# A change to a kernel

A Trainium2 kernel in Tile. Each change is traced through the code before it is run; then its result is given, and at the end why.

## The inputs

From the reference program:

~~~python
D_MODEL = 2048
BATCH = 1
SEQ = 512
DEPTH = 1
N_BRANCH = 4
BRANCH_WIDTH = D_MODEL // 4
LRU_WIDTH = BRANCH_WIDTH
LRU_BLOCKS = 8
LRU_BLOCK_DIM = LRU_WIDTH // LRU_BLOCKS
LRU_CONV = 4
LRU_C = 8.0
POOL_WIDTH = BRANCH_WIDTH
POOL_WINDOWS = (2, 4, 8, 16)
POOL_GROUPS = 4
POOL_GROUP_DIM = POOL_WIDTH // POOL_GROUPS
SCONV_WIDTH = BRANCH_WIDTH
SCONV_K = 3
ATTN_HEADS = 8
HEAD_DIM = BRANCH_WIDTH // ATTN_HEADS
ATTN_WIDTH = ATTN_HEADS * HEAD_DIM
Q_BLOCK = 128
D_FF = 4 * D_MODEL
EPS = 1e-6
IN_SIZES = (LRU_WIDTH, POOL_WIDTH, 3 * SCONV_WIDTH, 3 * ATTN_WIDTH, ATTN_HEADS, N_BRANCH * D_MODEL)
N_IN = sum(IN_SIZES)
kernel_name = "hybrid_gated_parallel_mixers"
_drawn_inputs = setup_inputs
def setup_inputs(seed: int = 0) -> dict:
    key = jax.random.key(seed)
    ks = jax.random.split(key, 24)
    L, D, W = DEPTH, D_MODEL, BRANCH_WIDTH
    nrm = lambda k, shape, fan: jax.random.normal(k, shape, jnp.float32) * (fan ** -0.5)
    u = jax.random.uniform(ks[9], (L, LRU_WIDTH), jnp.float32, 0.9, 0.999)
    a0 = u ** (1.0 / LRU_C)
    return {
        "x": jax.random.normal(ks[0], (BATCH, SEQ, D), jnp.float32),
        "norm_mix_g": 1.0 + 0.1 * jax.random.normal(ks[1], (L, D), jnp.float32),
        "w_in": nrm(ks[2], (L, D, N_IN), D),
        "lru_conv_w": nrm(ks[3], (L, LRU_CONV, LRU_WIDTH), LRU_CONV),
        "lru_conv_b": 0.02 * jax.random.normal(ks[4], (L, LRU_WIDTH), jnp.float32),
        "lru_wr": nrm(ks[5], (L, LRU_BLOCKS, LRU_BLOCK_DIM, LRU_BLOCK_DIM), LRU_BLOCK_DIM),
        "lru_br": 0.02 * jax.random.normal(ks[6], (L, LRU_WIDTH), jnp.float32),
        "lru_wi": nrm(ks[7], (L, LRU_BLOCKS, LRU_BLOCK_DIM, LRU_BLOCK_DIM), LRU_BLOCK_DIM),
        "lru_bi": 0.02 * jax.random.normal(ks[8], (L, LRU_WIDTH), jnp.float32),
        "lru_lambda": jnp.log(a0) - jnp.log1p(-a0),
        "pool_w": nrm(ks[10], (L, POOL_GROUPS, POOL_GROUP_DIM, POOL_GROUP_DIM), POOL_GROUP_DIM),
        "pool_scale": 1.0 + 0.1 * jax.random.normal(ks[11], (L, POOL_WIDTH), jnp.float32),
        "sconv_w": nrm(ks[12], (L, SCONV_K, SCONV_WIDTH), SCONV_K),
        "q_norm_g": 1.0 + 0.1 * jax.random.normal(ks[13], (L, HEAD_DIM), jnp.float32),
        "k_norm_g": 1.0 + 0.1 * jax.random.normal(ks[14], (L, HEAD_DIM), jnp.float32),
        "forget_b": jax.random.uniform(ks[15], (L, ATTN_HEADS), jnp.float32, 1.0, 5.0),
        "w_branch": nrm(ks[16], (L, N_BRANCH, W, D), W),
        "w_out": nrm(ks[17], (L, D, D), D),
        "norm_mlp_g": 1.0 + 0.1 * jax.random.normal(ks[18], (L, D), jnp.float32),
        "w_mlp_up": nrm(ks[19], (L, D, D_FF), D),
        "w_mlp_down": nrm(ks[20], (L, D_FF, D), D_FF),
    }
def setup_inputs(seed=0):
    import zlib
    import numpy as np
    out = dict(_drawn_inputs(seed))
    spreads = {}
    factors = {'lru_br': 45.046, 'lru_bi': 31.647, 'q_norm_g': 4.929, 'k_norm_g': 5.051}
    for name, (base, spread) in spreads.items():
        noise = np.random.default_rng([zlib.crc32(name.encode()), seed]).standard_normal(out[name].shape)
        drawn = base * np.exp(spread * noise) if base else spread * noise
        out[name] = __import__('jax').numpy.asarray(drawn.astype(out[name].dtype))
    for name, factor in factors.items():
        out[name] = (out[name] * factor).astype(out[name].dtype)
    return out
~~~

## The kernel

This version passes the check below. Parts that the changes do not touch are left out, as marked.

~~~python
import numpy as np
import concourse.bacc as bacc
import concourse.bass as bass
import concourse.tile as tile
from concourse import mybir
from concourse.bass_utils import run_bass_kernel_spmd
F32 = mybir.dt.float32
F32R = mybir.dt.float32r
AF = mybir.ActivationFunctionType
ALU = mybir.AluOpType
AX = mybir.AxisListType
PSUM = bass.MemoryType.PSUM
P = 128
S = 512
D = 2048
KT = D // P
TT = S // P
FF = 4 * D
# ... lines 19 to 21 left out
VW = 260
# ... lines 23 to 25 left out
_COLS = {}
# ... lines 27 to 71 left out
UP = FF // (2 * P)
PLAN = plan()
ROWS = {i: n for n, i in enumerate(i for i, c in enumerate(PLAN) if c[0] != "v")}
ROW = {PLAN[i]: n for i, n in ROWS.items()}
MAIN = 1 + max(i for i, c in enumerate(PLAN) if c[0] == "r")
def body(nc, tc, ctx, dram):
    pool = ctx.enter_context(tc.tile_pool(name="sb", bufs=1))
    psum = ctx.enter_context(tc.tile_pool(name="ps", bufs=1, space=PSUM))
    hbm = ctx.enter_context(tc.tile_pool(name="hbm", bufs=1, space=bass.MemoryType.DRAM))
    V, A, G, T = nc.vector, nc.scalar, nc.gpsimd, nc.tensor
    def const(name, shape, dt=F32):
        return pool.tile(shape, dt, name=name, tag=f"c_{name}", bufs=1)
    def opened(name, side):
        cm = tc.tile_pool(name=name, bufs=1, side=side, reuse_waits="tile")
        return cm, cm.__enter__()
    def closed(*pools):
        for cm, _ in pools:
            cm.__exit__(None, None, None)
    BUFS = {"a": 32, "y": 20, "k": 8, "m": 16, "g": 4, "s": 8}
    stage = {"g": pool}
# ... lines 92 to 95 left out
    stage.update(m=mpool[1], y=ypool[1], k=kpool[1], a=apool[1])
    def t512(tag, name, dt=F32, rows=P):
        return stage[tag].tile([rows, S], dt, name=name, tag=tag, bufs=BUFS[tag])
    def bank(name, tag="mm"):
        return psum.tile([P, 512], F32, name=name, tag=tag, bufs=4)
    def f(x):
        return x.bitcast(F32)
    weights = []
    def load(i):
        kind, _, c, h = PLAN[i]
        n, src = (4 * VW, dram["wv"][4 * h + c]) if kind == "v" else (1024, dram["w"][ROWS[i]])
        raw = pool.tile([P, n], F32, name=f"wr{i}", tag="raw", bufs=4)
        hi = pool.tile([P, n], F32R, name=f"wh{i}", tag="wh", bufs=3)
        lo = pool.tile([P, n], F32R, name=f"wl{i}", tag="wl", bufs=3)
        weights.append((hi, lo))
        return raw, hi, lo, src
    def fill(raw, hi, lo, src, sl=slice(None)):
        raw, hi, lo, src = (p[:, sl] for p in (raw, hi, lo, src))
        nc.sync.dma_start(raw, src)
        A.copy(hi, raw)
        V.tensor_tensor(out=lo, in0=raw, in1=f(hi), op=ALU.subtract)
# ... lines 117 to 126 left out
    clock = [0.0]
    chains = []
    def mm(out, w, x, start, stop, more=False):
# ... lines 130 to 136 left out
    def mm3(out, w, x, first=True, last=True, more=False):
        n = x[0].shape[-1]
        mm(out[:, :n], w[0], x[0], first, False, more)
        mm(out[:, :n], w[0], x[1], False, False, more)
        mm(out[:, :n], w[1], x[0], False, last, more)
# ... lines 142 to 147 left out
    def chain(steps):
        c = [steps, None]
        chains.append(c)
        advance(c)
        return c
# ... lines 153 to 157 left out
        while c in chains:
            clock[0] = max(clock[0], c[1])
            poll()
    def split(src, tag, name, scale=None):
        hi = t512(tag, f"{name}h", F32R)
        lo = t512(tag, f"{name}l", F32R)
        if scale is None:
            A.copy(hi, src)
            V.tensor_tensor(out=lo, in0=src, in1=f(hi), op=ALU.subtract)
        else:
            A.mul(hi, src, scale)
            V.scalar_tensor_tensor(out=lo, in0=src, scalar=scale, in1=f(hi), op0=ALU.mult, op1=ALU.subtract)
        return hi, lo
    def add_square(acc, src, tag, name, eng):
        sq = acc if name.endswith("_0") else t512(tag, f"sq{name}")
        A.activation(sq, src, AF.Square)
        if sq is not acc:
            eng.tensor_tensor(out=acc, in0=acc, in1=sq, op=ALU.add)
# ... lines 176 to 181 left out
    def pc(name, i=0, rows=P):
        c = _COLS[name][0] + i
        return par[:rows, c : c + 1]
    xg = []
    acc = t512("y", "acc1")
    pq, pk = bank("pq0", "aux"), bank("pk0", "aux")
    w0 = {}
    for k in range(KT):
        h, r = divmod(k, 8)
        if r == 0:
            w0 = {c: load(2 * h + e) for e, c in enumerate((XQ, XK))}
        raw = t512("m", f"xr{k}")
        for c in (XQ, XK):
            if r % 4 == 0:
                fill(*w0[c], slice(r * P, (r + 4) * P))
            if c == XQ and k == 0:
                nc.sync.dma_start(gm, dram["par"][:, :KT])
            if c == XQ:
                nc.sync.dma_start(raw, dram["xT"][k])
        xg.append(split(raw, "a", f"x{k}", gm[:, k : k + 1]))
        for c, ps in ((XQ, pq), (XK, pk)):
            mm3(ps, [p[:, r * P : (r + 1) * P] for p in w0[c][1:3]], xg[k], k == 0, k == KT - 1)
        add_square(acc, raw, "y", f"1_{k}", G)
# ... lines 205 to 207 left out
    for t_, n_ in ((ident, "ident"), (par, "par"), (rcnt, "rcnt")):
        nc.sync.dma_start(t_, dram[n_])
    eblk = const("eblk", [P, P], F32R)
    et = t512("y", "eblkf")[:, :P]
    V.memset(et, 0.0)
    for b in range(2):
        V.memset(et[64 * b : 64 * b + 64, 64 * b : 64 * b + 64], 1.0 / 64)
    V.tensor_copy(eblk, et)
    def recip(out, x):
        n = x.shape[-1]
        for h in (slice(0, n // 2), slice(n // 2, n)):
            V.reciprocal(out[:, h], x[:, h])
    def inv_sqrt(y, ms, v, s):
        A.activation(s, ms, AF.Sqrt)
        recip(y, s)
        V.tensor_tensor(out=v, in0=ms, in1=y, op=ALU.mult)
# ... lines 224 to 231 stand in the diff
        y, v, s = (const(f"{name}{c}", [P, TT]) for c in "yvs")
        V.tensor_scalar(v, b[:, :TT], 1.0 / D, EPS, ALU.mult, ALU.add)
        inv_sqrt(y, v, v, s)
        dg = []
# ... lines 236 to 242 stand in the diff
        rb = pool.tile([P, S], F32, name=f"{name}b", tag="rb", bufs=1)
        A.copy(rb, b)
        out.extend((y, rb))
    def cols(matrix, c, x, name):
        ps = bank(name)
        for h in range(2):
            hi, lo = chunk(("a", matrix, c, h))
            for k in range(8):
                w = (hi[:, k * P : (k + 1) * P], lo[:, k * P : (k + 1) * P])
                mm3(ps, w, x[8 * h + k], h == 0 and k == 0, h == 1 and k == 7)
                poll()
        return ps
    def rows(matrix, row, m, x, name):
        hi, lo = chunk(("r", matrix, row, 2 * m * P))
        for e in range(2):
            ps = bank(f"{name}_{m}{e}")
            for k in range(4):
                sl = slice((4 * e + k) * P, (4 * e + k + 1) * P)
                mm3(ps, (hi[:, sl], lo[:, sl]), x[k], k == 0, k == 3)
                poll()
            yield e, ps
    def proj(c, name, given=None, tag="y"):
        ps = given or cols("in", c, xg, f"p{name}")
        o = t512(tag, name)
        V.tensor_tensor(out=o, in0=ps, in1=n1[1], op=ALU.mult)
        return o
    qg8 = const("qg8", [P, 1])
    V.tensor_scalar(qg8, pc("qg"), 0.125, None, ALU.mult)
    def qk_norm(src, g, name):
        sq = t512("y", f"{name}sq")
        A.activation(sq, src, AF.Square)
        hi, lo = split(sq, "y", f"{name}q")
        yield 10
        ms = bank(f"{name}ms", "aux")
        mm(ms, eblk, hi, True, False)
        mm(ms, eblk, lo, False, True)
        v, s = t512("y", f"{name}v"), t512("y", f"{name}s")
        V.tensor_scalar(v, ms, EPS, None, ALU.add)
        inv_sqrt(sq, v, v, s)
        V.scalar_tensor_tensor(out=src, in0=src, scalar=g, in1=sq, op0=ALU.mult, op1=ALU.mult)
# ... lines 283 to 286 left out
        A.activation(w, az, AF.Sigmoid, scale=-1.0)
# ... lines 288 to 290 left out
        V.tensor_tensor(out=w, in0=w, in1=az, op=ALU.mult)
        V.tensor_tensor(out=w2, in0=w, in1=w, op=ALU.mult)
# ... lines 293 to 295 left out
        V.scalar_tensor_tensor(out=q, in0=q, scalar=1.0, in1=w, op0=ALU.add, op1=ALU.mult)
        return q
    def values(half):
        banks = [bank(f"pv{half}{t}", "aux" if half and t == 3 else "mm") for t in range(TT)]
        for c in range(4):
            w = chunk(("v", "in", c, half))
            for t in range(TT):
                for j in range(4):
                    k = 4 * c + j
                    xs = [p[:, t * P : (t + 1) * P] for p in xg[k]]
# ... lines 306 to 319 left out
        V.tensor_tensor(out=z, in0=z, in1=fb, op=ALU.add)
        fq = log1p_exp_neg_abs(z, lambda n: t512("y", n)[:, : TT * 8], "f")
        V.tensor_scalar(z, z, -1.0, 0.0, ALU.mult, ALU.max)
        V.scalar_tensor_tensor(out=z, in0=fq, scalar=2.0, in1=z, op0=ALU.mult, op1=ALU.add)
# ... lines 324 to 363 left out
            st = pool.tile([P, 4], F32, name=f"st{h}{t}", tag="st", bufs=6)
# ... lines 365 to 404 left out
    first = []
# ... lines 406 to 424 left out
    V.scalar_tensor_tensor(out=sp4, in0=lq, scalar=2.0, in1=sp4, op0=ALU.mult, op1=ALU.add)
# ... lines 426 to 437 left out
    def lru(c, x):
# ... lines 439 to 441 left out
        gates = []
        for n_, bias in (("wr", "br"), ("wi", "bi")):
            ps = bank(f"p{n_}{c}", "aux")
# ... lines 445 to 449 left out
        A.activation(s, s, AF.Tanh, scale=sp4[:, c : c + 1])
# ... lines 451 to 453 left out
        V.tensor_tensor(out=gi, in0=gi, in1=u, op=ALU.mult)
        V.tensor_tensor(out=gi, in0=gi, in1=rec, op=ALU.mult)
        a = u
        V.tensor_tensor(out=a, in0=s, in1=rec, op=ALU.mult)
        V.tensor_scalar(a, a, -2.0, 1.0, ALU.mult, ALU.add)
        A.activation(s, s, AF.Sqrt, scale=4.0)
        V.tensor_tensor(out=s, in0=s, in1=gi, op=ALU.mult)
# ... lines 461 to 463 left out
    def pooling(g, x):
# ... lines 465 to 471 left out
        V.tensor_tensor(out=cur[:, : win - 1], in0=cur[:, : win - 1], in1=rcnt[:, : win - 1], op=ALU.mult)
        V.tensor_scalar(cur[:, win - 1 :], cur[:, win - 1 :], 1.0 / win, None, ALU.mult)
        V.tensor_tensor(out=cur, in0=cur, in1=x, op=ALU.subtract)
        yield 13
        ps = bank(f"ppw{g}", "aux")
# ... lines 477 to 492 left out
        V.tensor_tensor(out=gc, in0=gc, in1=xx, op=ALU.mult)
        conv(gc, lambda k: pc("sconv", 4 * k + c), 3, xx)
        gb = proj(XB + c * P, f"gb{c}", tag="k")
        V.tensor_tensor(out=gb, in0=gb, in1=xx, op=ALU.mult)
# ... lines 497 to 502 left out
    H = 256
    ORDER = (1, 6, 7, 4, 5, 2, 3)
    AT = {1: 0, 5: 1, 2: 2, 3: 3, 6: 4, 7: 5, 4: 6}
    right = {}
    lz = []
    class Phase:
        def __init__(self, kind, a, b, ks):
            self.kind, self.a, self.b, self.ks = kind, a, b, ks
            self.w = len(ks) * P
            self.raws, self.sums = {}, {}
        def chunk(self, e, h, block):
            a, b = self.a, self.b
            if self.kind == "g":
                return ROW["a", "in", XG + b * D + (a + 8 * e) * P, h], block
            if self.kind == "u":
                return ROW["a", "up", (a + 32 * e) * P, h], block
            return ROW["a", "down", (a % 8 + 8 * e) * P, 4 * h + block // 8], block % 8
        def quarter(self, q):
            two = self.w <= 512
            key = q // 2 if two else q
            if key not in self.raws:
                t = pool.tile([P, 1024], F32, name=f"wq{self.kind}{self.a}_{self.b}_{q}", tag="raw", bufs=4)
                self.raws[key] = t
                for n, qq in enumerate((2 * key, 2 * key + 1) if two else (q,)):
                    e, h = QUARTERS[qq]
                    src = [self.chunk(e, h, b) for b, _ in self.ks]
                    at = 0
                    while at < len(src):
                        m = 1
                        while at + m < len(src) and src[at + m] == (src[at][0], src[at][1] + m):
                            m += 1
                        row, c = src[at]
                        dst = slice(512 * n + at * P, 512 * n + (at + m) * P)
                        nc.sync.dma_start(t[:, dst], dram["w"][row][:, c * P : (c + m) * P])
                        at += m
            o = 512 * (q % 2) if two else 0
            return self.raws[key][:, o : o + self.w]
        def room(self, n):
            two = self.w <= 512
            if n == 1 or not two:
# ... lines 543 to 595 stand in the diff
    def window(n, m):
        return [(J % UP, ("d", J)) for J in range(n, m)]
    def duo(kind, pairs, parts):
# ... lines 599 to 617 stand in the diff
    down_first = duo("d", [(0, 0), (1, 0)], [[window(0, 4), window(1, 4)], [window(4, 8), window(4, 9)]])
    down_pairs = [whole("d", n, 0, window(n, n + 8)) for n in range(2, UP)]
    def token_sums(t):
        b11, b12, b21, b22, t2, t3, t4 = (t[:, q * H : (q + 1) * H] for q in range(7))
        V.tensor_tensor(out=t3, in0=b22, in1=b12, op=ALU.subtract)
        V.tensor_tensor(out=b12, in0=b12, in1=b11, op=ALU.subtract)
# ... lines 624 to 685 stand in the diff
        for part in range(2):
            if part:
                between()
            for x in range(2):
                phase = phases[part][x]
# ... lines 691 to 712 stand in the diff
    rb1 = n1[1]
    closed(apool)
    for j in (4, 5):
        spools[j] = opened(f"s{j}", "right")
    for k in range(4):
        if k == 2:
            for c in list(chains):
                finish(c)
# ... lines 721 to 728 stand in the diff
            yh, yl, yr = (
                spools[j][1].tile([P, 7 * H], F32R, name=f"y2{n}", tag=n, bufs=1)
                for j, n in ((4, "sh4"), (4, "sl4"), (5, "sh5"))
            )
            y2 = []
            for q, y in enumerate(ys[2]):
                hi, lo = (yr[:, :S], yr[:, S : 2 * S]) if q == 3 else (t[:, q * S : (q + 1) * S] for t in (yh, yl))
                A.copy(hi, y)
                V.tensor_tensor(out=lo, in0=y, in1=f(hi), op=ALU.subtract)
# ... lines 738 to 750 stand in the diff
                    V.scalar_tensor_tensor(
                        out=t[:, sl], in0=x[:, sl], scalar=gm[:, j + 8 * e : j + 8 * e + 1], in1=rb1,
# ... lines 753 to 759 stand in the diff
                t = t512("g", f"b{k}{n}")
# ... lines 761 to 938 stand in the diff
    out = np.empty((len(ROWS), P, 1024), np.float32)
    for i, n in ROWS.items():
        c = PLAN[i]
        if c[0] == "a":
            _, m, col, h = c
            b = mats[m][h * 1024 : (h + 1) * 1024, col : col + P].reshape(8, P, P).transpose(1, 0, 2)
        else:
            _, m, row, col = c
            b = mats[m][row : row + W, col : col + 2 * P].reshape(4, P, 2, P).transpose(1, 2, 0, 3)
        out[n] = b.reshape(P, 1024)
    return out
def _block_diagonal(w):
    out = np.zeros((P, 4, P), np.float32)
# ... lines 952 to 955 left out
def kernel(**inputs):
    from contextlib import ExitStack
    a = {k: np.asarray(v)[0] for k, v in inputs.items()}
    par = np.zeros((P, NPAR), np.float32)
    def put(name, v):
        lo, hi = _COLS[name]
        par[: v.shape[0], lo:hi] = v
    chan = lambda v: v.reshape(-1, P).T
    put("g_mix", chan(a["norm_mix_g"]))
    put("g_mlp", chan(a["norm_mlp_g"]))
    put("lconv", chan(a["lru_conv_w"]))
    put("lconv_b", chan(a["lru_conv_b"]))
    put("br", chan(a["lru_br"]))
    put("bi", chan(a["lru_bi"]))
    put("lam", chan(a["lru_lambda"]))
    put("pscale", chan(a["pool_scale"]))
    put("sconv", chan(a["sconv_w"]))
    put("qg", np.tile(a["q_norm_g"], 2)[:, None])
    put("kg", np.tile(a["k_norm_g"], 2)[:, None])
    put("fb", np.tile(a["forget_b"], (P, TT)))
    arrays = {
        "xT": np.ascontiguousarray(a["x"].T.reshape(KT, P, S)),
# ... lines 978 to 990 left out
    dram = {
        n: nc.dram_tensor(f"in_{n}", v.shape, F32, kind="ExternalInput").ap() for n, v in arrays.items()
    }
    dram["out"] = nc.dram_tensor("out_y", (KT, P, S), F32, kind="ExternalOutput").ap()
    with tile.TileContext(nc) as tc, ExitStack() as ctx:
        ctx.enter_context(tc.manual_schedule(engines={mybir.EngineType.PE}))
# ... lines 997 to 999 left out
~~~

## The check

Each version is built for the chip and then run in the instruction-level simulator with its race detector on. The run must end, and the outputs must be finite and agree with the reference within bounds. A version can fail by a data race, a semaphore race, a deadlock, NaN or inf, wrong values, a read of memory that it has not written, or a refusal by the build. The simulator fills memory that was never written with NaN and refuses most reads of bytes that still belong to an earlier tile. Tile gives a tile its slot at its first write; tiles of one tag take their slots in the order in which the code first writes them, while other ready work may be reordered; a deadlock over slots is found when the kernel is built. The race detector takes semaphore waits and drains, with what follows from them, as order. Queue order serves between TensorE's matmuls and transposes, except in the row-tile case below; on another engine it does not order a compute instruction's write after an earlier compute instruction's read, whatever the distance. It also counts as data races, when nothing orders them, two engines on one PSUM bank and 32-partition quadrant, reads included; two matmuls from different row tiles of one tiling mode into one bank and quadrant; and two Pool instructions in which different Q7 cores both read or both write the same 16 partitions, the cores being counted from each operand's start partition. A wait on an engine's compute instruction covers its earlier compute instructions. Most reads of SBUF or PSUM bytes last written under another tensor's name are refused, padding included.

## Change 1, to the kernel above

~~~diff
--- before.py
+++ after.py
@@ -224,8 +224,8 @@
         V.tensor_tensor(out=v, in0=v, in1=y, op=ALU.mult)
         V.tensor_scalar(v, v, -0.5, 1.5, ALU.mult, ALU.add)
         V.tensor_tensor(out=y, in0=y, in1=v, op=ALU.mult)
-    def token_scale(acc, name, out):
-        yield 3
+    def token_scale(acc, name, out, waits=(3, 6)):
+        yield waits[0]
         b = bank(f"{name}p", "aux")
         for t in range(TT):
             mm(b[:, t : t + 1], acc[:, t * P : (t + 1) * P], ones[:, :1], True, True)
@@ -236,7 +236,7 @@
         for t in range(TT):
             dg.append(pool.tile([P, P], F32, name=f"{name}d{t}", tag="diag", bufs=4))
             V.tensor_scalar(dg[t], ident, y[:, t : t + 1], None, ALU.mult)
-        yield 6
+        yield waits[1]
         b = bank(f"{name}q", "aux")
         for t in range(TT):
             mm(b[:, t * P : (t + 1) * P], ones, dg[t], True, True)
@@ -543,53 +543,114 @@
                 self.z = lz[0][1].tile([P, 1024], F32, name=f"z{self.kind}{self.a}_{n}", tag="z", bufs=2)
             o = 512 * (n - 1) if two else 0
             return self.z[:, o : o + self.w]
+        def sums_of(self, i):
+            a11, a21, a22, a12 = (lambda q=q: self.quarter(q) for q in range(4))
+            sums = self.sums
+            def tt(out, x, y, op):
+                spend(self.w)
+                V.tensor_tensor(out=out, in0=x, in1=y, op=op)
+            def s1():
+                x, y = a21(), a22()
+                sums[1] = self.room(1)
+                tt(sums[1], x, y, ALU.add)
+            def s2():
+                x = a11()
+                sums[2] = self.room(2)
+                tt(sums[2], sums[1], x, ALU.subtract)
+            return {
+                1: [s1], 6: [s2], 7: [lambda: tt(a21(), a11(), a21(), ALU.subtract)],
+                3: [lambda: tt(sums[2], a12(), sums[2], ALU.subtract)],
+            }.get(i, [])
         def source(self, i):
-            a11, a21, a22, a12 = (lambda q=q: self.quarter(q) for q in range(4))
-            add = lambda out, x, y, op: V.tensor_tensor(out=out, in0=x, in1=y, op=op)
-            sums = self.sums
-            if i in (1, 2, 4):
-                return {1: a11, 2: a12, 4: a22}[i]()
-            if i == 6:
-                sums[1], x, y = self.room(1), a21(), a22()
-                add(sums[1], x, y, ALU.add)
-                sums[2] = self.room(2)
-                add(sums[2], sums[1], a11(), ALU.subtract)
-                return sums[2]
-            if i == 7:
-                add(a21(), a11(), a21(), ALU.subtract)
-                return a21()
-            if i == 5:
-                return sums[1]
-            add(sums[2], a12(), sums[2], ALU.subtract)
-            return sums[2]
+            if i in (5, 6, 3):
+                return self.sums[1 if i == 5 else 2]
+            return self.quarter({1: 0, 7: 1, 4: 2, 2: 3}[i])
         def groups(self):
             return ((1, 6), (7, 4), (5, 2), (3,)) if self.w <= 512 else tuple((i,) for i in ORDER)
-        def left(self, group):
-            hi, lo = (
-                pool.tile([P, 1024], F32R, name=f"u{q}{self.kind}{self.a}_{group[0]}", tag=f"w{q}", bufs=3)
-                for q in "hl"
+    class Item:
+        def __init__(self, phase, group):
+            self.phase, self.group = phase, group
+            self.name = f"{phase.kind}{phase.a}_{group[0]}"
+        def sums(self):
+            return [s for i in self.group for s in self.phase.sums_of(i)]
+        def cast(self):
+            self.hi, self.lo = (
+                pool.tile([P, 1024], F32R, name=f"u{q}{self.name}", tag=f"w{q}", bufs=3) for q in "hl"
             )
-            out = {}
-            for n, i in enumerate(group):
-                src = self.source(i)
-                sl = slice(512 * n, 512 * n + self.w)
-                A.copy(hi[:, sl], src)
-                V.tensor_tensor(out=lo[:, sl], in0=src, in1=f(hi[:, sl]), op=ALU.subtract)
-                out[i] = (hi[:, sl], lo[:, sl])
-            return out
-    stream = []
-    made = []
+            self.left = {}
+            for n, i in enumerate(self.group):
+                sl = slice(512 * n, 512 * n + self.phase.w)
+                A.copy(self.hi[:, sl], self.phase.source(i))
+                self.left[i] = (self.hi[:, sl], self.lo[:, sl])
+        def sub(self):
+            for i, (hi, lo) in self.left.items():
+                spend(self.phase.w)
+                V.tensor_tensor(out=lo, in0=self.phase.source(i), in1=f(hi), op=ALU.subtract)
+    class OutItem:
+        def __init__(self, c, h):
+            self.c, self.h = c, h
+        def sums(self):
+            return []
+        def cast(self):
+            c, h = self.c, self.h
+            self.raw = pool.tile([P, 1024], F32, name=f"wo{c}_{h}", tag="raw", bufs=4)
+            self.left = [pool.tile([P, 1024], F32R, name=f"wo{q}{c}_{h}", tag=f"w{q}", bufs=3) for q in "hl"]
+            nc.sync.dma_start(self.raw, dram["w"][ROW["a", "out", c * P, h]])
+            A.copy(self.left[0], self.raw)
+        def sub(self):
+            spend(1024)
+            V.tensor_tensor(out=self.left[1], in0=self.raw, in1=f(self.left[0]), op=ALU.subtract)
+    items = []
+    did = {"sums": 0, "cast": 0, "sub": 0}
     taken = [0]
+    later = []
+    pending = []
+    busy = [0.0]
+    def spend(n):
+        busy[0] += (0.06 + n / 960) / 1.09
+    def ensure(what, n):
+        n = min(n, len(items) - 1)
+        if what != "sums" and did[what] <= n:
+            ensure({"cast": "sums", "sub": "cast"}[what], n)
+        while did[what] <= n:
+            item = items[did[what]]
+            did[what] += 1
+            if what == "sums":
+                for s in item.sums():
+                    s()
+            else:
+                getattr(item, what)()
     def grow(n):
-        while len(made) < min(n, len(stream)):
-            made.append(stream[len(made)]())
-    def take(n=1):
-        i = taken[0]
-        taken[0] += n
-        grow(max(i + 3, i + n))
-        return made[i : i + n]
+        ensure("sub", n - 1)
+    def wait_for(fn, n=0, after=0.0):
+        later.append((clock[0] + after, n, fn))
+    def pop():
+        _, n, fn = later.pop(0)
+        spend(n) if n else None
+        fn()
+    def settle():
+        while pending:
+            pending.pop(0)()
+    def flush(until=lambda: False):
+        settle()
+        while later and not until():
+            pop()
+    def step(products):
+        n = taken[0]
+        taken[0] += 1
+        busy[0] = max(busy[0], clock[0])
+        ensure("cast", n + 2)
+        settle()
+        if did["sums"] <= n + 3 < len(items) and items[n + 3].sums():
+            ensure("sums", n + 3)
+        elif later and later[0][0] <= clock[0] + 1:
+            pop()
+        ensure("sub", n + 2)
+        pending.extend(products(items[n]))
+        while later and later[0][0] <= clock[0] and busy[0] + later[0][1] / 1000 <= clock[0]:
+            pop()
     def planned(phase):
-        stream.extend(lambda group=group: phase.left(group) for group in phase.groups())
+        items.extend(Item(phase, group) for group in phase.groups())
         return phase
     def eight(kind):
         return [(j, (kind, j)) for j in range(8)]
@@ -599,19 +660,12 @@
         return [[planned(Phase(kind, *pair, part)) for pair, part in zip(pairs, ps)] for ps in parts]
     def whole(kind, a, b, ks):
         return planned(Phase(kind, a, b, ks))
-    def out_chunk(c, h):
-        def make():
-            raw = pool.tile([P, 1024], F32, name=f"wo{c}_{h}", tag="raw", bufs=4)
-            hi, lo = (pool.tile([P, 1024], F32R, name=f"wo{q}{c}_{h}", tag=f"w{q}", bufs=3) for q in "hl")
-            fill(raw, hi, lo, dram["w"][ROW["a", "out", c * P, h]])
-            return hi, lo
-        return make
     GATES = [(j, k) for j in range(8) for k in range(4)]
     gate_pairs = [whole("g", *jk, eight("g")) for jk in GATES[:-2]]
     gate_last = duo("g", GATES[-2:], [[eight("g")[:4]] * 2, [eight("g")[4:]] * 2])
     for n in range(7):
-        stream.extend(out_chunk(c, h) for c in (n, n + 8) for h in range(2))
-    stream.extend(out_chunk(c, h) for h in range(2) for c in (7, 15))
+        items.extend(OutItem(c, h) for c in (n, n + 8) for h in range(2))
+    items.extend(OutItem(c, h) for h in range(2) for c in (7, 15))
     up_first = duo("u", [(0, 0), (1, 0)], [[eight("u")[:4]] * 2, [eight("u")[4:]] * 2])
     up_pairs = [whole("u", n, 0, eight("u")) for n in range(2, UP - 2)]
     up_last = duo("u", [(UP - 2, 0), (UP - 1, 0)], [[eight("u")[:4]] * 2, [eight("u")[4:]] * 2])
@@ -624,62 +678,66 @@
         V.tensor_tensor(out=t2, in0=b22, in1=b12, op=ALU.subtract)
         V.tensor_tensor(out=t4, in0=b21, in1=t2, op=ALU.subtract)
     spools = {}
-    def in_parts(key, src):
+    place = {}
+    def slot_of(key):
         kind, j = key
-        slot = j if kind == "g" else (j + 4) % 8
-        hi, lo = (
-            spools[slot][1].tile([P, 7 * H], F32R, name=f"s{q}{kind}{j}", tag=f"s{q}{slot}", bufs=1) for q in "hl"
-        )
-        A.copy(hi, src)
-        V.tensor_tensor(out=lo, in0=src, in1=f(hi), op=ALU.subtract)
-        right[key] = (hi, lo)
-    st3 = []
-    def wide(name, own=False):
-        where, tag, bufs = (st1, "st1", 1) if own else (st3[-1], "st3", 3)
-        return where[1].tile([P, 7 * H], F32, name=name, tag=tag, bufs=bufs)
-    def half_wide(name):
-        return st3[-1][1].tile([P, S], F32, name=name, tag="u", bufs=1)
-    def staged(src, name, own=False):
-        t = wide(name, own)
-        G.dma_start(t, src)
-        return t
-    def product(phase, i, left, ps, first, last, more, only=None):
-        ks = list(enumerate(phase.ks))
-        for n, (_, key) in ks if only is None else ks[only : only + 1]:
+        if kind == "g":
+            return j
+        if kind == "u" or j < 8:
+            return (j + 4) % 8
+        return {8: 4, 9: 5, 10: 8}[j] if j < 11 else slot_of((kind, j - 9))
+    def parts_of(key, src):
+        def first():
+            slot = slot_of(key)
+            hi, lo = (
+                spools[slot][1].tile([P, 7 * H], F32R, name=f"s{q}{key[0]}{key[1]}", tag=f"s{q}{slot}", bufs=1)
+                for q in "hl"
+            )
+            place[key] = (hi, lo)
+            A.copy(hi, src)
+        def second():
+            hi, lo = place[key]
+            V.tensor_tensor(out=lo, in0=src, in1=f(hi), op=ALU.subtract)
+            right[key] = (hi, lo)
+        return first, second
+    def in_parts(key, src, after=0.0):
+        first, second = parts_of(key, src)
+        wait_for(first, 0, after)
+        wait_for(second, 7 * H, after)
+    def wide(name, where, tag, bufs, cols=7 * H):
+        return where[1].tile([P, cols], F32, name=name, tag=tag, bufs=bufs)
+    def half_wide(name, where):
+        return wide(name, where, "u", 1, S)
+    def product(phase, i, left, ps, first, last, more):
+        for n, (_, key) in enumerate(phase.ks):
+            if key not in right:
+                flush(lambda: key in right)
             wk = [t[:, n * P : (n + 1) * P] for t in left[i]]
             xk = [t[:, AT[i] * H : (AT[i] + 1) * H] for t in right[key]]
-            mm3(ps, wk, xk, first and n == 0, last and n == len(ks) - 1, more)
+            mm3(ps, wk, xk, first and n == 0, last and n == len(phase.ks) - 1, more)
             poll()
     def blocks(out, u):
         return [out[:, q * H : (q + 1) * H] for q in range(4)] + [u[:, :H], u[:, H:]]
     def add(out, ps, x):
+        spend(H)
         V.tensor_tensor(out=out, in0=ps, in1=x, op=ALU.add)
     turn = [0]
-    def run_pair(phase, out, u, head=False):
+    def run_pair(phase, out, u):
         tag = ("mm", "aux")[turn[0] % 2]
         turn[0] += 1
         ps = {c: bank(f"p{phase.kind}{c}", tag)[:, :H] for c in "abcd"}
         at = {1: "a", 2: "a", 6: "b", 4: "b", 7: "c", 5: "d", 3: "d"}
         c11, c12, c21, c22, u2, u3 = blocks(out, u)
-        def result(i):
+        def products(item):
+            (i,) = item.group
             p = ps[at[i]]
+            product(phase, i, item.left, p, i not in (2, 3), True, i in (2, 3))
             if i in (1, 2):
-                A.copy(c11, p)
-            else:
-                add(*{6: (u2, p, c11), 7: (u3, p, u2), 4: (c21, p, u3), 5: (c22, p, u3), 3: (c12, p, u2)}[i])
-        order = list(ORDER)
-        if head:
-            lefts = take(2)
-            for n in range(len(phase.ks)):
-                for i, left in zip(order[:2], lefts):
-                    product(phase, i, left, ps[at[i]], True, True, False, n)
-            for i in order[:2]:
-                result(i)
-            order = order[2:]
-        for i in order:
-            (left,) = take()
-            product(phase, i, left, ps[at[i]], i not in (2, 3), True, i in (2, 3))
-            result(i)
+                return [lambda: A.copy(c11, p)]
+            args = {6: (u2, p, c11), 7: (u3, p, u2), 4: (c21, p, u3), 5: (c22, p, u3), 3: (c12, p, u2)}[i]
+            return [lambda: add(*args)]
+        for _ in ORDER:
+            step(products)
     def run_duo(phases, outs, between, after):
         turn[0] += 2
         ps = {i: bank(f"p{phases[0][0].kind}{i}", "mm" if n < 4 else "aux") for n, i in enumerate(ORDER)}
@@ -691,22 +749,24 @@
                 if part:
                     out, u = outs[x]()
                     c11, c12, c21, c22, u2, u3 = blocks(out, u)
-                for group in phase.groups():
-                    (left,) = take()
-                    for i in group:
+                def products(item):
+                    then = []
+                    for i in item.group:
                         p = ps[i][:, x * H : (x + 1) * H]
-                        product(phase, i, left, p, part == 0 and x == 0, part == 1 and x == 1, True)
+                        product(phase, i, item.left, p, part == 0 and x == 0, part == 1 and x == 1, True)
                         if part == 0:
                             continue
                         if i == 1:
-                            A.copy(c11, p)
-                        elif i == 5:
-                            add(c22, p, u3)
-                            add(c12, p, u2)
+                            then.append(lambda p=p: A.copy(c11, p))
                         else:
-                            add(*{
-                                6: (u2, p, c11), 7: (u3, p, u2), 4: (c21, p, u3), 2: (c11, p, c11), 3: (c12, p, c12),
-                            }[i])
+                            for args in {
+                                6: [(u2, p, c11)], 7: [(u3, p, u2)], 4: [(c21, p, u3)], 2: [(c11, p, c11)],
+                                5: [(c22, p, u3), (c12, p, u2)], 3: [(c12, p, c12)],
+                            }[i]:
+                                then.append(lambda args=args: add(*args))
+                    return then
+                for _ in phase.groups():
+                    step(products)
                 if part:
                     after[x](out)
     bkd = [[hbm.tile([P, 2 * S], F32, name=f"bk{k}{j}", tag=f"bk{k}{j}") for j in range(8)] for k in range(4)]
@@ -721,8 +781,10 @@
             closed(kpool, ypool, mpool)
             lz.append(opened("left_sums", "left"))
             st1 = opened("st1", "left")
+            ppool = opened("pp", "left")
             yspool = opened("ys", "left")
-            stage["s"] = yspool[1]
+            stage.update(s=yspool[1], p=ppool[1])
+            BUFS["p"] = 2
             for j in (6, 7, 0, 1, 2, 3):
                 spools[j] = opened(f"s{j}", "right")
         if k == 1:
@@ -738,13 +800,20 @@
                 y2.append((hi, lo))
         if k == 3:
             yk = y3
+            p, ip = t512("p", "p"), t512("p", "ip")
+            A.activation(p, rb1, AF.Square)
+            V.tensor_scalar(p, p, 1.0, None, ALU.add)
+            A.activation(ip, p, AF.Sqrt)
+            recip(p, rb1)
+            V.tensor_tensor(out=ip, in0=ip, in1=p, op=ALU.mult)
+            recip(p, ip)
         elif k < 2:
             yk = ys[0] if k == 0 else [split(y, "y", f"y{k}{q}") for q, y in enumerate(ys[k])]
         else:
             yk, y3 = y2, [split(y, "s", f"y3{q}") for q, y in enumerate(ys[3])]
             for j in (6, 7, 0, 1, 2, 3, 4, 5):
-                x = lz[0][1].tile([P, 1024], F32, name=f"x_{j}", tag="z", bufs=2)
-                t = wide(f"xs{j}", True)
+                x = wide(f"x_{j}", lz[0], "z", 2, 1024)
+                t = wide(f"xs{j}", st1, "st1", 1)
                 for e in range(2):
                     sl = slice(e * S, (e + 1) * S)
                     G.dma_start(x[:, sl], dram["xT"][j + 8 * e])
@@ -753,7 +822,8 @@
                         op0=ALU.mult, op1=ALU.mult,
                     )
                 token_sums(t)
-                in_parts(("g", j), t)
+                for part in parts_of(("g", j), t):
+                    part()
         for j in range(8):
             for e, ps in rows(f"branch{k}", 0, j, yk, f"pb{k}"):
                 n = 2 * j + e
@@ -761,178 +831,241 @@
                 A.copy(t, ps)
                 A.dma_start(bkd[k][n % 8][:, n // 8 * S : (n // 8 + 1) * S], t)
     closed(yspool)
-    st3.append(opened("st3", "left"))
+    ctx.enter_context(tc.manual_schedule(engines={mybir.EngineType.DVE, mybir.EngineType.Activation}))
     R = slice(0, 4 * H)
     md = {(q, n): hbm.tile([P, S], F32R, name=f"md{q}{n}", tag=f"md{q}{n}") for q in "hl" for n in range(KT)}
     mg = {}
-    merged = [None]
-    def gate_tiles(j, k):
+    gpool = opened("gates", "left")
+    gate_b = []
+    def next_b(n):
+        if n < len(GATES):
+            j, k = GATES[n]
+            b = wide(f"b{k}_{j}", gpool, "b", 1, 1024)
+            G.dma_start(b, bkd[k][j])
+            gate_b.append(b)
+    def merge(n, g):
+        j, k = GATES[n]
         if k == 0:
-            merged[0] = wide(f"mg{j}", True)
-        b = wide(f"b{k}_{j}")
-        G.dma_start(b[:, R], bkd[k][j])
-        return b
-    def merge(j, k, g, b):
+            merged[0] = wide(f"mg{j}", st1, "st1", 1)
         m = merged[0][:, R]
-        A.activation(g[:, R], g[:, R], AF.Sigmoid)
-        if k == 0:
-            V.tensor_tensor(out=m, in0=g[:, R], in1=b[:, R], op=ALU.mult)
-            return
-        V.tensor_tensor(out=g[:, R], in0=g[:, R], in1=b[:, R], op=ALU.mult)
-        V.tensor_tensor(out=m, in0=m, in1=g[:, R], op=ALU.add)
+        while len(gate_b) <= n:
+            pop()
+        b = gate_b[n]
+        def first():
+            V.tensor_tensor(out=m if k == 0 else g, in0=g, in1=b, op=ALU.mult)
+            next_b(n + 1)
+        wait_for(lambda: A.activation(g, g, AF.Sigmoid))
+        wait_for(first, 1024)
+        if k:
+            wait_for(lambda: V.tensor_tensor(out=m, in0=m, in1=g, op=ALU.add), 1024)
         if k == 3 and j < 7:
             for e in range(2):
-                n = j + 8 * e
-                for q, t in zip("hl", split(merged[0][:, e * S : (e + 1) * S], "g", f"ms{n}")):
-                    G.dma_start(md[q, n], t)
-    for phase, (j, k) in zip(gate_pairs, GATES):
-        b = gate_tiles(j, k)
-        g = wide(f"g{k}_{j}")
-        run_pair(phase, g, half_wide(f"u{k}_{j}"))
-        merge(j, k, g, b)
+                q = j + 8 * e
+                src = m[:, e * S : (e + 1) * S]
+                hi, lo = (t512("g", f"ms{q}{c}", F32R) for c in "hl")
+                def low(src=src, hi=hi, lo=lo, q=q):
+                    V.tensor_tensor(out=lo, in0=src, in1=f(hi), op=ALU.subtract)
+                    G.dma_start(md["h", q], hi)
+                    G.dma_start(md["l", q], lo)
+                wait_for(lambda src=src, hi=hi: A.copy(hi, src))
+                wait_for(low, S)
+    merged = [None]
+    next_b(0)
+    def gate_tiles(n):
+        j, k = GATES[n]
+        return wide(f"g{k}_{j}", gpool, "r", 2, 1024), half_wide(f"u{k}_{j}", gpool)
+    for n, phase in enumerate(gate_pairs):
+        g, u = gate_tiles(n)
+        run_pair(phase, g, u)
+        merge(n, g)
     mgpool = []
     def load_merged():
         closed(*(spools[j] for j in (3, 2, 1, 0)))
         mgpool.append(opened("merged", "right"))
         stage["a"] = mgpool[0][1]
         BUFS["a"] = 28
-        for n in [j + 8 * e for e in range(2) for j in range(7)]:
+        for n in (*range(7), *range(8, 15)):
             mg[n] = [t512("a", f"mg{q}{n}", F32R) for q in "hl"]
             for q, t in zip("hl", mg[n]):
                 G.dma_start(t, md[q, n])
-    gate_b = {}
-    def last_gate(x):
-        j, k = GATES[x - 2]
-        def tiles():
-            gate_b[x] = gate_tiles(j, k)
-            return wide(f"g{k}_{j}"), half_wide(f"u{k}_{j}")
-        return tiles, lambda g: merge(j, k, g, gate_b[x])
-    run_duo(gate_last, [last_gate(x)[0] for x in range(2)], load_merged, [last_gate(x)[1] for x in range(2)])
-    closed(st3.pop())
+    run_duo(
+        gate_last, [lambda n=n: gate_tiles(n) for n in (30, 31)], load_merged,
+        [lambda g, n=n: merge(n, g) for n in (30, 31)],
+    )
+    flush()
+    closed(gpool)
     opool = opened("out", "left")
     stage.update(r=opool[1], q=opool[1])
-    BUFS.update(r=4, q=4)
+    BUFS.update(r=3, q=4)
     for e in range(2):
         hi, lo = (t512("q", f"mg{q}{7 + 8 * e}", F32R) for q in "hl")
         src = merged[0][:, e * S : (e + 1) * S]
         A.copy(hi, src)
         V.tensor_tensor(out=lo, in0=src, in1=f(hi), op=ALU.subtract)
         mg[7 + 8 * e] = (hi, lo)
-    p, ip = t512("g", "p"), t512("g", "ip")
-    A.activation(p, rb1, AF.Square)
-    V.tensor_scalar(p, p, 1.0, None, ALU.add)
-    A.activation(ip, p, AF.Sqrt)
-    recip(p, rb1)
-    V.tensor_tensor(out=ip, in0=ip, in1=p, op=ALU.mult)
-    recip(p, ip)
     acc = t512("g", "acc2")
     x1d = [hbm.tile([P, 2 * S], F32, name=f"x1d{n}", tag=f"x1d{n}") for n in range(8)]
     zd = {
         k: [hbm.tile([P, 7 * H], F32, name=f"z{k}{j}", tag=f"z{k}{j}") for j in range(n)]
         for k, n in (("u", 8), ("d", UP))
     }
+    factors = {}
+    def add_in(out, a, b):
+        V.tensor_tensor(out=out, in0=a, in1=b, op=ALU.add)
     def residual(n, ps):
+        j, e = n % 8, n // 8
         r = t512("r", f"x1_{n}")
         G.dma_start(r, dram["xT"][n])
-        V.tensor_tensor(out=r, in0=ps, in1=r, op=ALU.add)
-        G.dma_start(x1d[n % 8][:, n // 8 * S : (n // 8 + 1) * S], r)
-        add_square(acc, r, "g", f"2_{n}", V)
-        return r
-    def next_factors(j, rs):
-        if j % 2:
-            o = wide(f"x2_{j}", True)
-        else:
-            o = opool[1].tile([P, 7 * H], F32, name=f"x2_{j}", tag="o", bufs=1)
-        for e, r in enumerate(rs):
+        def first():
+            spend(S)
+            add_in(r, ps, r)
+            G.dma_start(x1d[j][:, e * S : (e + 1) * S], r)
+        if e == 0:
+            factors[j] = wide(f"x2_{j}", *((st1, "st1", 1) if j % 2 else (opool, "o", 1)))
+        o = factors[j]
+        def square():
+            sq = acc if n == 0 else t512("g", f"sq{n}")
+            A.activation(sq, r, AF.Square)
+            if n:
+                wait_for(lambda: add_in(acc, acc, sq), S)
+        def scaled():
             V.scalar_tensor_tensor(
-                out=o[:, e * S : (e + 1) * S], in0=r, scalar=pc("g_mlp", j + 8 * e), in1=p, op0=ALU.mult, op1=ALU.mult,
+                out=o[:, e * S : (e + 1) * S], in0=r, scalar=pc("g_mlp", n), in1=p, op0=ALU.mult, op1=ALU.mult,
             )
-        token_sums(o)
-        if j < 4:
-            in_parts(("u", j), o)
-        elif j < 7:
-            G.dma_start(zd["u"][j], o)
-        return o
-    KS = (*range(7), *range(8, 15), 7, 15)
+            if e:
+                wait_for(sums, 4 * 300)
+        def sums():
+            token_sums(o)
+            if j < 4:
+                in_parts(("u", j), o)
+            elif j < 7:
+                G.dma_start(zd["u"][j], o)
+        wait_for(scaled, S)
+        wait_for(square)
+        return [first]
     for j in range(7):
-        rs = []
         for n in (j, j + 8):
             ps = bank(f"pw{n}")
-            w = take(2)
-            for k in KS:
-                wk = [t[:, k % 8 * P : (k % 8 + 1) * P] for t in w[k // 8]]
-                mm3(ps, wk, mg[k], k == KS[0], k == KS[-1])
-            rs.append(residual(n, ps))
-        next_factors(j, rs)
+            before = None
+            for h in range(2):
+                def products(item):
+                    ks = [8 * h + k for k in range(8)]
+                    ws = {h: item.left}
+                    if n == 0:
+                        ks = [*range(7)] if h == 0 else [*range(8, 15), 7, 15]
+                        ws[0] = before or item.left
+                    for k in ks:
+                        wk = [t[:, k % 8 * P : (k % 8 + 1) * P] for t in ws[k // 8]]
+                        mm3(ps, wk, mg[k], k == 0, h == 1 and k == ks[-1])
+                    return residual(n, ps) if h else []
+                step(products)
+                before = items[taken[0] - 1].left
     last = {n: bank(f"pw{n}") for n in (7, 15)}
     for h in range(2):
-        w = take(2)
-        for k in range(8):
-            for (n, ps), wn in zip(last.items(), w):
-                wk = [t[:, k * P : (k + 1) * P] for t in wn]
-                mm3(ps, wk, mg[8 * h + k], h == 0 and k == 0, h == 1 and k == 7)
-    o = next_factors(7, [residual(n, ps) for n, ps in last.items()])
+        def products(item):
+            other = items[taken[0]].left
+            for k in range(8):
+                for (n, ps), w in zip(last.items(), (item.left, other)):
+                    wk = [t[:, k * P : (k + 1) * P] for t in w]
+                    mm3(ps, wk, mg[8 * h + k], h == 0 and k == 0, h == 1 and k == 7)
+            return []
+        step(products)
+        step(lambda item: [r for n, ps in last.items() for r in residual(n, ps)] if h else [])
+    flush()
+    up_scale = t512("g", "ups")
+    A.copy(up_scale, ip)
     closed(mgpool[0])
     for j in range(4):
         spools[j] = opened(f"t{j}", "right")
-    in_parts(("u", 7), o)
-    closed(opool)
-    st3.append(opened("st3b", "left"))
-    for j in range(4, 7):
-        in_parts(("u", j), staged(zd["u"][j], f"stu{j}"))
+    in_parts(("u", 7), factors[7])
+    closed(opool, ppool)
+    upool = opened("up", "left")
     n2 = []
-    scale = chain(token_scale(acc, "r2", n2))
+    scale = chain(token_scale(acc, "r2", n2, (6, 12)))
+    def bring(keys, wheres, gap):
+        loaded = {}
+        def load(n):
+            if n < len(keys):
+                kind, j = keys[n]
+                loaded[n] = wide(f"st{kind}{j}", *wheres[n % len(wheres)])
+                G.dma_start(loaded[n], zd[kind][j % UP])
+        def parts(n):
+            if n == len(keys):
+                return
+            first, second = parts_of(keys[n], loaded[n])
+            def then():
+                second()
+                load(n + len(wheres))
+                parts(n + 1)
+            after = gap(n) if n >= len(wheres) else 0
+            wait_for(first, 0, after)
+            wait_for(then, 7 * H, after)
+        for n in range(len(wheres)):
+            load(n)
+        return lambda: parts(0)
+    ST1, ST = (st1, "st1", 1), (upool, "s", 1)
+    bring([("u", 4)], [ST], None)()
+    wait_for(lambda: bring([("u", 5), ("u", 6)], [ST1, ST], None)())
     def up_tiles(n):
-        return wide(f"h{n}"), half_wide(f"uu{n}")
+        return wide(f"h{n}", upool, "o", 2), half_wide(f"uu{n}", upool)
     def hidden(n, o):
         if n == 0:
             finish(scale)
-            V.tensor_tensor(out=ip, in0=ip, in1=n2[1], op=ALU.mult)
+            V.tensor_tensor(out=up_scale, in0=up_scale, in1=n2[1], op=ALU.mult)
+        def scaled(e):
+            r = o[:, e * S : (e + 1) * S]
+            V.scalar_tensor_tensor(out=r, in0=r, scalar=0.0, in1=up_scale, op0=ALU.max, op1=ALU.mult)
+        def sums():
+            token_sums(o)
+            G.dma_start(zd["d"][n], o)
         for e in range(2):
-            r = o[:, e * S : (e + 1) * S]
-            V.scalar_tensor_tensor(out=r, in0=r, scalar=0.0, in1=ip, op0=ALU.max, op1=ALU.mult)
-        A.activation(o[:, R], o[:, R], AF.Square)
-        token_sums(o)
-        G.dma_start(zd["d"][n], o)
-    def down_factors(n):
-        in_parts(("d", n), staged(zd["d"][n % UP], f"std{n}", n % 2 == 0))
-    run_duo(up_first, [lambda n=n: up_tiles(n) for n in range(2)], lambda: None, [lambda o, n=n: hidden(n, o) for n in range(2)])
+            wait_for(lambda e=e: scaled(e), S)
+        wait_for(lambda: A.activation(o[:, R], o[:, R], AF.Square))
+        wait_for(sums, 4 * 300)
+    run_duo(
+        up_first, [lambda n=n: up_tiles(n) for n in range(2)], lambda: None,
+        [lambda o, n=n: hidden(n, o) for n in range(2)],
+    )
     for n, phase in enumerate(up_pairs, 2):
         o, u = up_tiles(n)
         run_pair(phase, o, u)
         hidden(n, o)
+    brought = bring([("d", J) for J in range(10)], [ST1, ST], lambda n: 5 if n == 4 else 3)
     run_duo(
-        up_last, [lambda n=n: up_tiles(n) for n in (UP - 2, UP - 1)],
-        lambda: [down_factors(n) for n in range(4)], [lambda o, n=n: hidden(n, o) for n in (UP - 2, UP - 1)],
+        up_last, [lambda n=n: up_tiles(n) for n in (UP - 2, UP - 1)], brought,
+        [lambda o, n=n: hidden(n, o) for n in (UP - 2, UP - 1)],
     )
-    for n in range(4, 8):
-        down_factors(n)
-    def down_tiles(n):
-        return wide(f"y{n}"), half_wide(f"ud{n}")
     def put(n, r):
         q = n % 8
-        if n < UP - 8:
-            G.dma_start(x1d[q], r[:, R], accum_op=ALU.add)
-        else:
-            x1 = wide(f"x1r{n}")
-            G.dma_start(x1[:, R], x1d[q])
-            V.tensor_tensor(out=r[:, R], in0=r[:, R], in1=x1[:, R], op=ALU.add)
-            for e in range(2):
-                nc.sync.dma_start(dram["out"][q + 8 * e], r[:, e * S : (e + 1) * S])
+        if n < UP - 1:
+            G.dma_start(x1d[q], r, accum_op=ALU.add)
+            if n >= UP - 8:
+                for e in range(2):
+                    nc.sync.dma_start(dram["out"][q + 8 * e], x1d[q][:, e * S : (e + 1) * S])
+            return
+        x1 = wide(f"x1r{n}", st1, "st1", 1)[:, R]
+        G.dma_start(x1, x1d[q])
+        for e in range(2):
+            sl = slice(e * S, (e + 1) * S)
+            add_in(r[:, sl], r[:, sl], x1[:, sl])
+            nc.sync.dma_start(dram["out"][q + 8 * e], r[:, sl])
     run_duo(
-        down_first, [lambda n=n: down_tiles(n) for n in range(2)], lambda: down_factors(8),
-        [lambda r, n=n: put(n, r) for n in range(2)],
+        down_first, [lambda n=n: (wide(f"y{n}", upool, "o", 2)[:, R], half_wide(f"ud{n}", upool)) for n in range(2)],
+        lambda: None, [lambda r, n=n: wait_for(lambda: put(n, r)) for n in range(2)],
     )
-    down_factors(9)
+    flush()
+    closed(upool)
+    spools[8] = opened("s8", "left")
+    dpool = opened("down", "left")
     for n, phase in enumerate(down_pairs, 2):
+        r, u = wide(f"y{n}", dpool, "r", 2, 1024), half_wide(f"ud{n}", dpool)
         if n + 1 < UP:
-            t = staged(zd["d"][(n + 8) % UP], f"std{n + 8}", True)
-        r, u = down_tiles(n)
-        run_pair(phase, r, u, head=True)
-        if n + 1 < UP:
-            in_parts(("d", n + 8), t)
-        put(n, r)
-    closed(st3.pop(), st1, lz[0], *(spools[j] for j in (3, 2, 1, 0, 7, 6, 5, 4)))
+            load = bring([("d", n + 8)], [ST1], None)
+            wait_for(load, 0, 6)
+        run_pair(phase, r, u)
+        wait_for(lambda n=n, r=r: put(n, r))
+    flush()
+    closed(dpool, spools[8], st1, lz[0], *(spools[j] for j in (3, 2, 1, 0, 7, 6, 5, 4)))
 def _pack(w_in, w_branch, w_out, w_up, w_down):
     mats = {"in": w_in, "out": w_out, "up": w_up, "down": w_down}
     mats.update((f"branch{k}", w_branch[k]) for k in range(4))
~~~

### Trace

1. Hunks, in order.
 - `token_scale` gets `waits=(3, 6)`.
 - `Phase.source` is divided into `sums_of` and `source`. `Item`/`OutItem` with `sums`, `cast`, `sub` replace `left`/`take`/`out_chunk` (tags `raw` 4, `wh`/`wl` 3, `z` 2). New scheduler state: `later`, `pending`, `busy`, `step`, `pop`, `settle`, `flush`.
 - `in_parts` becomes two deferred halves; `slot_of` gives d10 a slot 8.
 - `run_pair` and `run_duo` return PSUM evacuations as `pending` lambdas.
 - A `pp` pool (tag `p`, 2) holds `p`, `ip`, now computed at k == 3.
 - DVE and Activation go under `manual_schedule`.
 - Gates use `gpool` (`b` 1, `r` 2, `u` 1); merge is deferred.
 - The out projection has `residual` deferring `scaled` and `square` and returning `[first]`; tags `r` 3, `o` 1, `g` 4.
 - Up and down use `bring`, `upool`, `dpool`, `s8`; `put` accumulates in DRAM.

2. Pools. Left stack: lz, st1, pp, ys; ys closes, then gates, out, `closed(opool, ppool)`, up, s8, down, then `closed(dpool, spools[8], st1, lz[0], ...)`. Right: 3,2,1,0 close, merged opens and closes, t0..t3 open. Both sides are last-in, first-out. Some widths are printed but the total cannot be formed.

3. Weight slots. Does the cast of item m meet a slot still in use? `ensure("cast", n + 2)` runs in step n, so item m is cast in step m-2 and takes the slot of m-3, whose matmuls were written in step m-3. The exception is n == 0 in the out loop, where `ws[0] = before or item.left` reads item i in step i+1, after the cast of i+3. That cast waits for PE only; those matmuls need items i, i+1 and `mg`, all made earlier. No cycle.

4. `raw` and `z`. For a whole phase (indices 0..6), sums of index 7 run in step 4. `sums[1]` was last read by the sub of index 4, in step 2. `sums[2]` is replaced by sums of index 8 in step 5, after the sub of index 6 in step 4. `raw` slots follow write order q1, q2, q0, q3, and q1, q2 are last read by the subs of indices 2 and 3. For w = 512, each phase takes two raws and one z, so two phases fit. Closed.

5. PSUM and late lambdas. In `run_pair`, item 1's `A.copy(c11, p)` runs at the `settle()` of the next step, before products 2 reach bank a. 6 is evacuated before 4 reuses b, and 5 before 3 resumes d. In `run_duo`, c11 is rebound for x = 1, but the only lambda that looks it up late is that of i == 1, settled within the same x; the adds bind `args`. Closed.

6. Does a deferred consumer ever run before the pending lambda that produces its input? `merge` and `hidden` are called after `run_pair` or `after[x]`, outside `step`. The next `step` calls `settle()` before its pops, and `flush` settles first. The pops in `merge` (`while len(gate_b) <= n: pop()`) are of the earlier gate. These close.

7. The same question for `residual`. It is called inside `products`: `return residual(n, ps) if h else []`. Its body executes `wait_for(scaled, S)` and `wait_for(square)` at once, and only returns `[first]`. `step` ends with `pending.extend(products(items[n]))` followed by `while later and later[0][0] <= clock[0] and busy[0] + later[0][1] / 1000 <= clock[0]: pop()`. No `settle()` stands between. The just-queued `scaled` is stamped `clock[0] + 0`, so its time condition holds at once.

8. Does the busy condition hold? `busy` starts the step at no less than the clock. An h = 1 step then spends about one sub, (0.06 + 1024/960)/1.09 = 1.03, and perhaps one pop of at most 1.77. The clock advances by 24 matmuls of N = 512. The clock increment is in left-out lines, but `spend` counts microseconds, and the Trainium skill on TensorE gives about N/2.4 ns, 0.213 us each when warm: about 5.1 us. So `busy + 0.512` is below the clock by a microsecond or more.
 A standing backlog could hide it. Per j there are four steps, about 20 us; DVE has 4 subs (4.1), two firsts, two scaled, two adds (3.2), sums (1.2) and second (1.8): about 10 us. The queue drains, so `scaled` reaches the head inside its own step for most n. A backlog from the gates' `flush()` could shield only the first few.

9. Effect for such an n. Written order becomes: `G.dma_start(r, dram["xT"][n])`; `scaled`, giving o = r·g·p; `square`, giving sq = r²; then, in the next step's settle, `first` with `add_in(r, ps, r)`. Tile keeps the written order of these conflicting accesses to `r`, so `scaled` and `square` read plain x, not x plus the mixer output. All reads are of written bytes and all dependencies are tracked, so no race, NaN or stale read comes of it. `x1d` still gets the right sum, but the MLP's factors and `acc2` lack the mixer output. For 7 and 15, the last `step` has no matmul, so the clock stands still and `scaled` waits until `flush()` settles; those two are right.

10. Slots in the out loop. `sq` uses three of the four `g` slots beside `acc2`; the add follows in the queue as it drains. `r` (3) repeats six steps later. `x2_j` alternates `o` and `st1`, so reuse is two j apart. No cycle at this drain rate.

11. `bring` for d0..d9. d4 takes slot 0 of u4, read until the end of `up_last`. With forced pops only before a (5, 2) item and DVE loaded with about 25 us in an 18 us part, d4 is not written early. d9 takes the slot of d1, read through part 0 of `down_first`; the gaps of 3 and 5 and the DVE load put it later. This depends on the estimate, so a small chance of a slot deadlock stays. d(n+8) for n >= 3 takes the slot of d(n-1), whose products are written; n = 30 loads d38 from `zd["d"][6]`. `x1d` accumulations and the later reads are tracked in DRAM.

12. Forecast. The most certain fault is step 7: the pops at the end of `step` run `scaled` and `square` before the pending `first`. It gives finite values with the mixer output missing from the MLP input for most channel tiles, beyond a check that the hi/lo split is built to meet. A slot deadlock at build would come first, but the traced slots do not show one. Wrong values are expected.

Verdict before the run: it gives wrong values (chance of passing: 9 in 100).

### Result

The version deadlocked.

~~~text
DeadlockException: Deadlock detected!
Tile h2_14497 (needed by I-14536, InstTensorCopy from kernel.py::736) is waiting for a slot of tag 'o' of pool 'up' (bufs=2); all of that tag's slots are held by h0_14223, h1_14373.
Tile wqu3_0_3_14826 (needed by I-14827, InstDMACopy from kernel.py::536) is waiting for a slot of tag 'raw' of pool 'sb' (bufs=4); all of that tag's slots are held by wqu2_0_3_14595, wqu3_0_0_14662, wqu3_0_1_14629, wqu3_0_2_14631.
If the tiles on a line above must be live at the same time, raise bufs= for their tag or give some of them another tag.
  line 1128, in kernel: with tile.TileContext(nc) as tc, ExitStack() as ctx:
~~~

## Trying a fix

I-14536 is `A.copy(c11, p)` for h2. Tag `o` has two slots, held by h0 and h1; the raw line is this stall further on. The change defers four `hidden(0)` entries. Forced flushes for u4 to u7 leave `busy` likely ahead of the clock, and the x = 1 steps of part 1 find sums in `items[n + 3]`, so force no pop; item 1 of u2 forces one. h0's remaining square or sums then stand behind the copy on a manually ordered engine. h0's last use must be written before h2's first write, so `up_tiles` pops until then, as `merge` does for its gates. y0 and y1 are covered by the flush for d7. Step 7's `residual` order, hidden so far, is mended too: `first` queues its own consumers.

~~~diff
--- before.py
+++ after.py
@@ -921,4 +921,6 @@
             add_in(r, ps, r)
             G.dma_start(x1d[j][:, e * S : (e + 1) * S], r)
+            wait_for(scaled, S)
+            wait_for(square)
         if e == 0:
             factors[j] = wide(f"x2_{j}", *((st1, "st1", 1) if j % 2 else (opool, "o", 1)))
@@ -941,6 +943,4 @@
             elif j < 7:
                 G.dma_start(zd["u"][j], o)
-        wait_for(scaled, S)
-        wait_for(square)
         return [first]
     for j in range(7):
@@ -1007,5 +1007,8 @@
     bring([("u", 4)], [ST], None)()
     wait_for(lambda: bring([("u", 5), ("u", 6)], [ST1, ST], None)())
+    drained = set()
     def up_tiles(n):
+        while n > 1 and n - 2 not in drained:
+            pop()
         return wide(f"h{n}", upool, "o", 2), half_wide(f"uu{n}", upool)
     def hidden(n, o):
@@ -1019,4 +1022,5 @@
             token_sums(o)
             G.dma_start(zd["d"][n], o)
+            drained.add(n)
         for e in range(2):
             wait_for(lambda e=e: scaled(e), S)
~~~

Each h tile is now requested only after the DMA of the one two before it has been written, so the two `o` slots suffice in `up_pairs` and `up_last`. The popped entries read tiles whose pending adds have already settled. Queuing `scaled` and `square` after `first` puts the mixer output into the MLP, with `r` still reused six steps later. No tile or space is added. The unseen remainder, chiefly slot timing of d4 to d9 and the down phase, keeps real risk. Chance of passing: 62 in 100.

The patched version passed the check.

The run confirms the two mends together: the build ends and the values agree; the patched version was not run on a chip. Neither mend was tested alone. The patch cures the slot fault, giving up some deferral where `up_tiles` pops early. One reading needs correction: h0's `sums` use Vector, so they stand behind an add reading `c11`, not behind the Activation copy. Only one pop is forced before the copy. How many of the four entries the time test released cannot be read here, because the clock increment is in left-out lines.

## Why change 1 failed

Under manual order, the last use of a tile must not stand, on its engine, behind the first write of the tile that takes its slot or behind anything that waits on that write, nor need a result that does. Earlier, `hidden` did its work at once, which protected these lines. For `residual` the rule is that a consumer may be popped only once its producer has been written; queued inside `first`, it cannot overtake `add_in`.

On a chip. The build stops while the instructions are being ordered, so no program exists and nothing reaches a chip.

The trace in hindsight. No step visited tag `o` of `upool`: step 2 only checked how the pools nest, and step 10 checked `x2_j` in another pool. Step 11 had the deciding fact, "forced pops only before a (5, 2) item", but used it for the `d` tiles alone. Whole phases have single items, so there the same test also forces a pop ahead of 4, 5 and 2; neither count was set against `hidden`'s four `wait_for` calls. Step 12 dismissed a slot deadlock from the tags that had been traced.

Step 6 asked whether deferred consumers run too early, but not whether they run too late.

Step 7's fault was in the failing code, but the build stopped first, so its effect was never run.

To carry over. When work on a tile is deferred into a queue under manual scheduling, count the pops that are forced before the write that takes over the tile's slot. Pops that depend on a time estimate do not guarantee that the slot is released.
